# A change to a kernel

A Trainium2 kernel in Tile. Each change is traced through the code before it is run; then its result is given, and at the end why.

## The inputs

From the reference program:

~~~python
D_MODEL = 1024
BATCH = 1
SEQ = 256
DEPTH = 1
GRID_W = 64
N_MEM = 256
EPS = 1e-6
ATT_HEADS = 8
ATT_KV_HEADS = 2
ATT_HEAD_DIM = 64
ATT_WIDTH = ATT_HEADS * ATT_HEAD_DIM
KV_WIDTH = ATT_KV_HEADS * ATT_HEAD_DIM
ROPE_THETA = 10000.0
Q_BLOCK = 128
SGU_GROUPS = 4
SGU_WIDTH = 512
SGU_GROUP_CH = SGU_WIDTH // SGU_GROUPS
SGU_CHUNK = 128
IN_COLS = ATT_WIDTH + 2 * KV_WIDTH + 2 * SGU_WIDTH + 2 * D_MODEL
X_HEADS = 4
X_HEAD_DIM = 128
X_WIDTH = X_HEADS * X_HEAD_DIM
N_GROUPS = 4
EXPERTS_PER_GROUP = 4
N_EXPERTS = N_GROUPS * EXPERTS_PER_GROUP
TOP_K = 2
D_EXPERT = 512
DEPTH_2 = 2
N_MIXERS = 4
HEADS_PER_GROUP = 4
GROUP_WIDTH = D_MODEL // N_MIXERS
HD = GROUP_WIDTH // HEADS_PER_GROUP
MIX_WIDTH = N_MIXERS * GROUP_WIDTH
NSA_HEADS = HEADS_PER_GROUP
NSA_CMP_LEN = 32
NSA_CMP_STRIDE = 16
NSA_CMP_HIDDEN = 4 * HD
NSA_SEL_LEN = 64
NSA_TOPK = 16
NSA_WINDOW = 512
DIFF_HEADS = HEADS_PER_GROUP
DIFF_QK_DIM = HD // 2
DIFF_V_DIM = HD
GLA_HEADS = HEADS_PER_GROUP
HG_DK = HD
def setup_inputs(seed=0):
    out = dict(first_inputs(seed))
    for name, value in second_inputs(seed + 1).items():
        if name != "x":
            out[name + "_2"] = value
    return out
def setup_inputs(seed=0):
    import zlib
    import numpy as np
    out = dict(_drawn_inputs(seed))
    spreads = {}
    factors = {'nsa_qk_gain_2': 3.591,
     'diff_qk_gain_2': 3.562,
     'gla_norm_2': 2.947,
     'hgrn_norm_2': 3.634,
     'ple_norm_2': 19.249,
     'diff_lambda_2': 2.776,
     'diff_norm_2': 4.055}
    for name, (base, spread) in spreads.items():
        noise = np.random.default_rng([zlib.crc32(name.encode()), seed]).standard_normal(out[name].shape)
        drawn = base * np.exp(spread * noise) if base else spread * noise
        out[name] = __import__('jax').numpy.asarray(drawn.astype(out[name].dtype))
    for name, factor in factors.items():
        out[name] = (out[name] * factor).astype(out[name].dtype)
    return out
~~~

## The kernel

This version passes the check below. Parts that the changes do not touch are left out, as marked.

~~~python
import math
from contextlib import ExitStack, contextmanager
from functools import partial
from types import SimpleNamespace
import numpy as np
import concourse.bass as bass
import concourse.tile as tile
from concourse import mybir
from concourse._compat import with_exitstack
F32 = mybir.dt.float32
F32R = mybir.dt.float32r
BF16 = mybir.dt.bfloat16
I32 = mybir.dt.int32
U32 = mybir.dt.uint32
AF = mybir.ActivationFunctionType
ALU = mybir.AluOpType
AX = mybir.AxisListType
PSUM = bass.MemoryType.PSUM
S = 256
D = 1024
NEG = -1e30
EPS = 1e-6
def _cols(w, width):
    k, n = w.shape
    return w.reshape(k // 128, 128, n // width, width).transpose(2, 1, 0, 3)
def _rows(w, rows):
    k, n = w.shape
    return w.reshape(k // (128 * rows), rows, 128, n).transpose(0, 2, 1, 3)
def _gcol(g):
    return g.reshape(-1, 128).T
def _constants():
    f = np.float32
# ... lines 33 to 39 stand in the diff
    c["uincl"] = (r[:, None] <= r[None, :]).astype(f)
    c["causal"] = np.where(r[None, :] <= r[:, None], f(0), f(NEG))
    c["slots"] = np.broadcast_to(np.arange(128, dtype=f) - 1000, (128, 128))
    c["lower"] = np.broadcast_to(np.tri(8, k=-1, dtype=f).reshape(1, 64), (128, 64))
    for lv in (1, 2, 4, 8, 16):
        same = (r[:, None] // (2 * lv)) == (r[None, :] // (2 * lv))
        m = same & ((r[:, None] // lv) % 2 == 0) & ((r[None, :] // lv) % 2 == 1)
        c[f"lev{lv}"] = m.astype(f)[:, (r // lv) % 2 == 1]
    rows = S // 64
    row_ids = np.repeat(np.arange(rows), 64).astype(f)
    col_ids = np.tile(np.arange(64), rows).astype(f)
    inv = (f(10000.0) ** (-np.arange(16, dtype=f) / f(16))).astype(f)
    ang = np.concatenate([row_ids[:, None] * inv, col_ids[:, None] * inv], -1).astype(f)
    cc, ss = np.cos(ang), np.sin(ang)
    c["cos"] = np.repeat(cc, 2, 1).reshape(2, 128, 64).transpose(1, 0, 2).reshape(128, 128)
    sg = np.stack([-ss, ss], -1).reshape(S, 64)
    c["sin"] = sg.reshape(2, 128, 64).transpose(1, 0, 2).reshape(128, 128)
    n = np.arange(15)
    ok = (n[None, :] * 16 + 31) <= np.arange(S)[:, None]
    okp = np.zeros((2, 128, 16), f)
    okp[:, :, :15] = ok.reshape(2, 128, 15)
    c["cmpok"] = okp.transpose(1, 0, 2).reshape(128, 32)
    bb = np.full((2, 128, 16), NEG, f)
    bb[:, :, :15] = np.where(ok, f(0), f(NEG)).reshape(2, 128, 15)
    c["cmpbias"] = bb.transpose(1, 0, 2).reshape(128, 32)
    return c
_CONSTS = _constants()
_COFF = {}
_n = 0
for _k, _v in _CONSTS.items():
    _COFF[_k] = (_n, _v.shape[1])
    _n += _v.shape[1]
_CW = _n
_ROWS1 = [("g_q", 64), ("g_k", 64), ("ln_g", 512), ("ln_b", 512), ("b_s", 512), ("b_rg", 4), ("b_re", 16)]
_ROWS2 = [("b_gate", 128), ("lambda", 128)]
_IN2 = [256, 64, 64, 64, 64, 64, 64, 12, 256, 256, 256, 128, 128, 256, 16, 256, 256, 256, 256, 256]
def _offs(spec):
    o, n = {}, 0
    for k, w in spec:
        o[k] = (n, w)
        n += w
    return o, n
_R1, _R1W = _offs(_ROWS1)
_R2, _R2W = _offs(_ROWS2)
_ORDER1 = (
    "mn ck0 ck1 cv0 cv1 xn q0 q1 q2 tb ro v0 v1 ln u0 u1 tq h0 h1 g0 h2 h3 g1 h4 h5 g2 h6 h7 g3 s0 s1 "
    "g4 g5 g6 g7 m0 m1 m2 m3 m4 m5 m6 m7 a0 a1 a2 a3 b0 b1 b2 b3 cn cq0 ch0 ch1 cq1 ch2 ch3 ce0 ce1")
_ORDER2 = (
    "si di0 di1 gi nr sn ga dn s0 qk lq su l s1 s2 l64 c0 l32 dv l16 s3 d0 lv0 d1 d2 og0 c1 l8 l4 lv1 l2 og1 "
    "c2 l1 d3 l128 do c3 l0 m0 m1 lo m2 a0 e0 m3 a1 a2 b0 e1 b1 a3 e2 b2 e3 b3")
# ... lines 90 to 92 left out
_QPERM = np.concatenate([np.arange(h * 64, h * 64 + 64) for p in range(4) for h in (p, p + 4)])
def _layout(i):
    a = {}
    cat = np.concatenate
    a["x"] = i["x"].reshape(2, 128, D).transpose(1, 0, 2)
    a["mem"] = i["mem"].reshape(2, 128, D).transpose(1, 0, 2)
    a["consts"] = cat([np.asarray(v, np.float32) for v in _CONSTS.values()], 1)
# ... lines 100 to 107 left out
    q, k, v, su, sv, ga, gb = np.split(w, [512, 640, 768, 1280, 1792, 2816], axis=1)
# ... lines 109 to 117 left out
    gu = np.stack([i["w_gate"][0], i["w_up"][0]], 1).reshape(16, 2, 2, 4, 128, 512)
    a["w_gu1"] = gu.transpose(0, 1, 2, 4, 3, 5)
    a["w_d1"] = i["w_down"][0].reshape(16, 4, 128, 2, 512).transpose(0, 3, 2, 1, 4)
    for l in range(2):
        off = np.cumsum([0] + _IN2)
# ... lines 123 to 132 left out
        a[f"gc_{l}"] = np.stack([np.tile(g[0], 2), np.tile(g[2], 2), np.tile(g[3], 2), np.tile(g[1], 2),
                                 np.tile(dg[0], 4), np.tile(dg[1], 4)], 1)
        a[f"norms_{l}"] = cat([np.tile(i["diff_norm_2"][l], 4), np.tile(i["gla_norm_2"][l], 4),
                               np.tile(i["hgrn_norm_2"][l], 4)]).reshape(1, -1)
# ... lines 137 to 146 left out
    gu = np.stack([i["moe_w_gate_2"][0], i["moe_w_up_2"][0]], 1).reshape(8, 2, 2, 4, 128, 7, 512)
    a["w_gu2"] = gu.transpose(0, 5, 1, 2, 4, 3, 6)
    a["w_d2"] = i["moe_w_down_2"][0].reshape(8, 7, 2, 2, 128, D).transpose(0, 1, 2, 4, 3, 5)
    a["lb"] = i["hgrn_lb_logits_2"].reshape(1, 512)
    return {k: np.ascontiguousarray(v) for k, v in a.items()}
# ... lines 152 to 158 left out
class _Tiles:
    def __init__(self, early, first, rest):
        self.early, self.first, self.rest = early, first, rest
    def tile(self, shape, dt, name, tag=None, **k):
        return (self.first if (tag or name) in self.early else self.rest).tile(shape, dt, name=name, tag=tag or name, **k)
class _Prog:
    def __init__(self, ctx, tc, io, dump):
        self.tc, self.nc, self.io, self.dump_to = tc, tc.nc, io, dump
# ... lines 167 to 175 left out
        self.sp = None
# ... lines 177 to 180 left out
        self.psC = _Banks(*ones)
# ... lines 182 to 185 left out
        self.ident = self.c("ident")
# ... lines 187 to 189 left out
        self.side = []
# ... lines 191 to 196 left out
        self.mm_ins = None
# ... lines 198 to 201 left out
    def phase(self, name, hl, raw=0, early=(), whole=False, **counts):
        self.counts = counts
        with ExitStack() as ctx:
            pool = lambda n, bufs: ctx.enter_context(self.tc.tile_pool(name=name + n, bufs=bufs))
            first, dead = self.raws, early and pool("_e", 2)
            if raw:
                self.raws = [pool("_r", raw)] * raw + first
# ... lines 209 to 215 left out
            self.raws, self.hl = first, self.hls
        self.sp = None
    def c(self, name):
        o, w = _COFF[name]
        return self.consts[:, o:o + w]
# ... lines 221 to 224 left out
        return self.sp.tile([128, 2048], dt, name=name, tag="t8", bufs=self.counts["t8"])
# ... lines 226 to 228 left out
        return self.sp.tile(shape, dt, name=name, tag=tag, bufs=self.counts[tag])
    def bank(self, pool, name):
        return pool.take(name)
# ... lines 232 to 242 left out
    def load_halves(self, ap):
        ap = ap.rearrange("p k c -> p (k c)")
        pool = self.raws[self.turn_of % len(self.raws)]
        if pool is not self.hls[0] or self.turn_of == len(self.raws) and self.once:
            w = self.load(ap)
            return w[:, :1024], w[:, 1024:]
        self.turn_of += 1
        w = [pool.tile([128, 1024], F32R, name=n).bitcast(F32) for n in ("wh", "wl")]
        for i in range(2):
            self.nc.sync.dma_start(w[i], ap[:, i * 1024:(i + 1) * 1024])
        return w
    def load_ahead(self, *aps):
        for ap in aps:
            w = self.base.tile([128, 2048], F32, name="raw")
            self.nc.sync.dma_start(w[:, :ap.shape[1]], ap)
            self.ahead.append(w)
    def split(self, src):
# ... lines 260 to 265 left out
        hi = nc.scalar.copy(wh, src)
        lo = nc.vector.tensor_tensor(wl, src, wh.bitcast(F32), op=ALU.subtract)
# ... lines 268 to 279 left out
    def behind(self, ins, last):
        for i, to in zip(ins, last):
# ... lines 282 to 285 left out
    def mm3(self, out, lhs, rhs, first, last):
        nc = self.nc
        nc.tensor.matmul(out, lhs[0], rhs[1], start=first, stop=False)
        nc.tensor.matmul(out, lhs[1], rhs[0], start=False, stop=False)
        self.mm_ins = nc.tensor.matmul(out, lhs[0], rhs[0], start=False, stop=last)
    def warm(self, n):
        ps = self.bank(self.psC, "ps_w")
        for _ in range(n):
            ins = self.nc.tensor.matmul(ps, self.still, self.still[:, None, :].to_broadcast([128, 4, 128]), start=True, stop=True)
            self.behind((ins,), (self.mm_ins,))
# ... lines 296 to 316 left out
    def zero(self, t, to=0.0):
# ... lines 318 to 329 left out
    def scale_by(self, x, rs):
        nc = self.nc
        xs = self.t8("xs").rearrange("p (t d) -> p t d", t=2)
        for c in range(2):
            sl = slice(c * 512, (c + 1) * 512)
            for t in range(2):
                nc.vector.tensor_scalar(xs[:, t, sl], x[:, t, sl], rs[:, t:t + 1], None, op0=ALU.mult)
        return xs
# ... lines 338 to 355 left out
    def split_evac(self, hi, lo, src, scale=None):
        nc = self.nc
        if scale is None:
            return nc.scalar.copy(hi, src), nc.vector.tensor_tensor(lo, src, hi.bitcast(F32), op=ALU.subtract)
        return (nc.scalar.activation(hi, src, AF.Identity, scale=scale),
                nc.vector.scalar_tensor_tensor(lo, src, scale, hi.bitcast(F32), op0=ALU.mult, op1=ALU.subtract))
    def transposed(self, xs, gain, pool=None, tag="t8"):
# ... lines 363 to 365 left out
        for k2 in range(4):
            ps = self.bank(pool, "ps_tr").rearrange("p (k t) -> p k t", k=2)
            for k in range(2):
                for t in range(2):
                    nc.tensor.transpose(ps[:, k, t * 128:(t + 1) * 128],
                                        xs[:, t, (2 * k2 + k) * 128:(2 * k2 + k + 1) * 128], self.ident)
            for k in range(2):
                kk = 2 * k2 + k
                ins = self.split_evac(hi[:, kk], lo[:, kk], ps[:, k], gain[:, kk:kk + 1])
        self.gates, self.tr_ins = [()] * 2 + [ins] * 8, ins
        return hi, lo
    def part_out(self, w, ps, xt, k0, n, g, first, last):
        nc = self.nc
        for t in range(2):
            for k in range(n):
                self.mm3(ps[:, t], [a[:, k0 + k, t * 128:(t + 1) * 128] for a in xt],
                         [a[:, k * 256:(k + 1) * 256] for a in w], first and k + t == 0, last and t == 1 and k + 1 == n)
        if last:
            xs = self.x[:, :, g * 256:(g + 1) * 256]
            nc.vector.tensor_tensor(xs, xs, ps, op=ALU.add)
            self.squares(g, 4)
    def turned(self, src, name, pool):
        ps = self.bank(pool, name).rearrange("p (c t) -> p c t", c=2)
        for c in range(2):
            for t in range(2):
                self.nc.tensor.transpose(ps[:, c, t * 128:(t + 1) * 128], src(c, t), self.ident)
        return ps
    def attend(self, sc):
# ... lines 394 to 403 left out
        ps = self.turned(lambda c, t: pr[:, t, c * 128:(c + 1) * 128], "ps_p", self.psS)
        p_t = self.sp.tile([128, 2, 256], F32, name="p_t", bufs=4)
        nc.scalar.copy(p_t, ps)
        return p_t
    def mixer1(self):
        nc, io = self.nc, self.io
# ... lines 410 to 431 left out
        def cross_k(g):
            if g == 0:
                v.ck_t = self.t4("ck_t", [128, 4, 256])
            nc.scalar.copy(v.ck_t[:, 2 * g:2 * g + 2], cols_of(v.mt, io["w_ckv"][g], "ps_ck"))
        def cross_v(g):
            if g == 0:
                v.cv = self.t4("cv", [128, 2, 512])
            nc.scalar.copy(v.cv[:, :, g * 256:(g + 1) * 256], rows_of(v.mt, io["w_ckv"][2 + g], "ps_cv"))
# ... lines 440 to 455 left out
        def qkv(g):
# ... lines 457 to 459 left out
            if g < 2:
                nc.scalar.copy(v.qk[:, :, g * 256:(g + 1) * 256], ps)
            else:
                nc.scalar.copy(v.qk[:, :, 512:640], ps[:, :, :128])
                nc.scalar.copy(v.v, ps[:, :, 128:])
# ... lines 465 to 511 left out
        def turn_qk():
# ... lines 513 to 516 left out
            for t in range(2):
                nc.tensor.transpose(ps[:, t * 128:(t + 1) * 128], qk[:, t, 512:640], self.ident)
# ... lines 519 to 523 left out
        def head(h):
# ... lines 525 to 535 left out
            for k in range(2):
                for i, a in enumerate((v.p_t, p_t)):
                    sl = slice(64 * i, 64 * i + 64)
                    nc.tensor.matmul(o[sl], v.v[:, k, sl], a[:, k], start=k == 0, stop=k == 1)
            self.split_evac(v.ot[0][:, p], v.ot[1][:, p], o)
        def unit_mix(g2):
# ... lines 542 to 555 left out
            sl = slice(2 * g2, 2 * g2 + 2)
            nc.vector.tensor_tensor(tmp, tmp, v.u_t[:, sl], op=ALU.mult)
            self.split_evac(v.st[0][:, sl], v.st[1][:, sl], tmp)
# ... lines 559 to 578 left out
        def out(g, i):
            if i == 0:
# ... lines 581 to 583 left out
                v.out.append((w, self.bank(self.psA, "ps_r").rearrange("p (t c) -> p t c", t=2)))
# ... lines 585 to 594 left out
        def cross_head(h):
# ... lines 596 to 602 left out
            self.split_evac(v.ot[0][:, h], v.ot[1][:, h], o)
        def cross_out(i):
# ... lines 605 to 607 left out
            for g in range(2):
                w = self.split(v.wc[g][:, i * 1024:(i + 1) * 1024])
                for t in range(2):
# ... lines 611 to 613 left out
                    if i == 1:
                        xs = self.x[:, t, g * 512:(g + 1) * 512]
                        nc.vector.tensor_tensor(xs, xs, v.pc[g][t], op=ALU.add)
                        self.squares(g, 2, (t,))
        steps = dict(mn=mem_norm, xn=norm, ln=unit_norm, tb=tables, ro=rotate, tq=turn_qk, cn=cross_norm)
        def many(name, n, f):
            for i in range(n):
                steps[f"{name}{i}"] = partial(f, i)
# ... lines 622 to 629 left out
    def load_consts(self):
        nc, io = self.nc, self.io
        o, w = _COFF["ident"]
        nc.sync.dma_start(self.ident, io["consts"][:, o:o + w])
        nc.sync.dma_start(self.gcols, io["gcols"].rearrange("p (n k) -> p n k", k=8))
    def load_x(self):
        nc, io = self.nc, self.io
        nc.sync.dma_start(self.x, io["x"])
        o, w = _COFF["ident"]
# ... lines 639 to 657 left out
    def fill(self, n=1):
        for _ in range(n):
            if self.side:
                self.side.pop(0)()
    def before(self, v):
# ... lines 663 to 668 left out
        nc.vector.tensor_tensor(eq, other, own, op=ALU.is_equal)
# ... lines 670 to 692 left out
    def ranks(self, mask, n):
        nc = self.nc
        ps = self.bank(self.psC, "ps_rk")[:, :2 * n].rearrange("p (t n) -> p t n", t=2)
        before = self.c("before").bitcast(BF16)
# ... lines 697 to 699 left out
        rk = self.small("ranks", 2, n)
        nc.vector.scalar_tensor_tensor(rk, mask, -1000.0, ps, op0=ALU.mult, op1=ALU.add)
        return rk
    def split_rows(self, rs):
# ... lines 704 to 706 left out
        for t in range(2):
            for c in range(2):
                sl = slice(c * 512, (c + 1) * 512)
# ... lines 710 to 712 left out
        def low(t, c, last=None):
            sl = slice(c * 512, (c + 1) * 512)
            ins = nc.vector.scalar_tensor_tensor(l[:, t, sl], self.x[:, t, sl], rs[:, t:t + 1], h[:, t, sl].bitcast(F32),
                                                 op0=ALU.mult, op1=ALU.subtract)
            self.behind((ins,), (last,))
# ... lines 718 to 722 left out
    def overflow_flag(self, mask, n, rows):
        nc = self.nc
        ps = self.bank(self.psC, "ps_ct")[:, :n]
        for t in range(2):
            nc.tensor.matmul(ps, self.c("before").bitcast(BF16)[:, 128:], mask[:, t], start=t == 0, stop=t == 1)
        m = self.small("cnt", 1)
        nc.vector.tensor_reduce(m, ps, axis=AX.X, op=ALU.max)
# ... lines 730 to 732 left out
    def overflow(self, flag, parts, gain, comb, rk, n, rows, nf, gu, down):
        nc, tc = self.nc, self.tc
        over = self.small("over", 2, n)
        nc.vector.scalar_tensor_tensor(over, rk, rows - 1000.5, comb, op0=ALU.is_gt, op1=ALU.mult)
        some = nc.values_load(flag[0:1, 0:1])
        raws, self.raws, ahead, self.ahead = self.raws, [r for r in self.raws if r not in (self.base, self.hls[0])], self.ahead, []
        with tc.If(some > 0):
            idr = self.sp.tile([128, 128], F32R, name="idr", bufs=1)
            nc.vector.tensor_copy(idr, self.ident)
            xt = self.t8("xo").rearrange("p (k t) -> p k t", k=8)
            for k in range(8):
                ps = self.bank(self.psC, "ps_xo")[:, :256]
                for t in range(2):
                    for h in range(2):
                        nc.tensor.matmul(ps[:, t * 128:(t + 1) * 128], parts[h][:, t, k * 128:(k + 1) * 128], idr,
# ... lines 748 to 752 left out
            with tc.For_i(0, n, 1) as e:
# ... lines 754 to 756 left out
                for f in range(nf):
                    acc = []
                    for a, pool in ((0, self.psB), (1, self.psC)):
                        self.turn_of = 0
                        w = [self.load(gu(e, f, a, c)).rearrange("p (k c) -> p k c", k=4) for c in range(2)]
# ... lines 762 to 766 left out
                        acc.append(pss)
                    ht = self.t8("hto")[:, :1024].rearrange("p (k t) -> p k t", k=4)
                    for m in range(2):
                        sl = slice(2 * m, 2 * m + 2)
                        nc.scalar.activation(ht[:, sl], acc[0][m], AF.Silu)
                        nc.vector.tensor_tensor(ht[:, sl], ht[:, sl], acc[1][m], op=ALU.mult)
                    for c in range(2):
                        w = self.load(down(e, f, c))
                        for q, k, h, r in self.down_parts(w, nf, c):
                            for t in range(2):
                                nc.tensor.matmul(y[2 * t + h], ht[:, k, t * 128:(t + 1) * 128], r,
                                                 start=f == 0 and k == 0, stop=f == nf - 1 and k == 3)
                for t in range(2):
                    for c in range(2):
                        xo = self.x[:, t, c * 512:(c + 1) * 512]
                        nc.vector.scalar_tensor_tensor(xo, y[2 * t + c], oc[:, t:t + 1], xo, op0=ALU.mult, op1=ALU.add)
            for c in range(2):
                self.squares(c, 2)
        self.raws, self.ahead = raws, ahead
    def down_parts(self, w, nf, c):
        for q in range(4):
            part = w[:, q * 512:(q + 1) * 512]
            yield (q, q, c, part) if nf == 1 else (q, 2 * c + q // 2, q % 2, part)
    def moe1(self):
        nc, io = self.nc, self.io
        gain = self.gcols[:, 3]
        rs = self.rstd_x()
        self.once = [self.t8("x_t")]
        ps = self.logits(gain, self.w_r[0], 20, self.once[0])
        lg = self.small("lg", 2, 20)
        for t in range(2):
            nc.vector.scalar_tensor_tensor(lg[:, t], ps[:, t], rs[:, t:t + 1], self.b_r, op0=ALU.mult, op1=ALU.add)
        parts, low, rows = self.split_rows(rs)
        low(0, 0), low(0, 1)
        r = self.before(lg.rearrange("p t (s n) -> p (t s) n", n=4)).rearrange("p (t s) n -> p t s n", t=2)
        sh = [128, 2, 4, 4]
        sel = self.small("sel", 2, 4)
        selb = sel[:, :, :, None].to_broadcast(sh)
        mask = self.sp.tile([128, 2, 16], BF16, name="mask", bufs=1)
        groups = lambda a: a.rearrange("p t (g e) -> p t g e", g=4)
        nc.vector.tensor_scalar(sel, r[:, :, 0], 0.5, None, op0=ALU.is_lt)
        for t in range(2):
            ins = nc.vector.scalar_tensor_tensor(groups(mask)[:, t], r[:, t, 1:], 1.5, selb[:, t], op0=ALU.is_lt, op1=ALU.mult)
        low(1, 0, ins)
        rk = self.ranks(mask, 16)
        full, es, m4 = self.small("full", 2, 4, 4), self.small("es", 2, 4), self.small("m4", 2, 4)
        for a, o in ((groups(lg[:, :, 4:]), es), (groups(mask), m4)):
            nc.vector.tensor_tensor(full, a, selb, op=ALU.mult)
            nc.vector.tensor_reduce(o, full.rearrange("p t g e -> p t e g"), axis=AX.X, op=ALU.add)
        gv = self.shares("grp_s", self.exps("grp", lg[:, :, :4], 4), 4)
        w4 = self.top2(es, 4, m4)
        nc.vector.tensor_tensor(w4, w4, gv[:, :, None].to_broadcast([128, 2, 4]), op=ALU.mult)
        comb = self.small("comb", 2, 16)
# ... lines 820 to 913 stand in the diff
                nc.vector.tensor_tensor(xs, xs, y[2 * t + c], op=ALU.add)
                self.squares(c, 2, (t,))
        w = io["w_in2_0"].rearrange("g p k c -> g p (k c)")
        self.load_ahead(io["g_final"].broadcast_to([128, D]), w[3], w[4], w[5])
        self.overflow(flag, parts, gain, comb, rk, 16, 64, 1,
                      lambda e, f, a, c: io["w_gu1"][bass.ds(e, 1), a, c].rearrange("o p k c -> (o p) (k c)"),
                      lambda e, f, c: io["w_d1"][bass.ds(e, 1), c].rearrange("o p k c -> (o p) (k c)"))
        self.dump("x3", self.x)
    def norm2(self, l, gain):
        nc = self.nc
        if not self.first_norm:
            self.warm(16)
            return self.transposed(self.rms_x(), gain)
        self.first_norm, x = False, self.x
        self.warm(16)
        g = self.load(self.io["g_final"].broadcast_to([128, D]), D)
        ss = self.sum_x()
        rs, rq = (self.sp.tile([128, 2], F32, name="rs") for _ in range(2))
        self.rsqrt(rs, ss, 1.0 / D, EPS, 2)
        for c in range(2):
            for t in range(2):
                sl = slice(c * 512, (c + 1) * 512)
                nc.vector.tensor_tensor(x[:, t, sl], x[:, t, sl], g[:, sl], op=ALU.mult)
                nc.scalar.activation(self.junk[:, :512], x[:, t, sl], AF.Square, accum_out=self.ss[:, t, c:c + 1])
        su = self.sp.tile([128, 2], F32, name="ss")
        nc.vector.tensor_reduce(su, self.ss[:, :, :2], axis=AX.X, op=ALU.add)
        nc.vector.tensor_tensor(rq, rs, rs, op=ALU.mult)
        nc.vector.tensor_tensor(su, su, rq, op=ALU.mult)
        self.rsqrt(rq, su, 1.0 / D, EPS, 2)
        nc.vector.tensor_tensor(rq, rq, rs, op=ALU.mult)
        xs = self.scale_by(x, rq)
        xt = self.transposed(xs, gain)
        for c in range(2):
            for t in range(2):
                sl = slice(c * 512, (c + 1) * 512)
                nc.gpsimd.tensor_scalar(x[:, t, sl], x[:, t, sl], rs[:, t:t + 1], None, op0=ALU.mult)
        return xt
    def head_rstd(self, name, x, d, pool=True):
        nc = self.nc
        n = x.shape[2]
        r = self.sp.tile([128, 2, n // d], F32, name=name, bufs=1)
        for t in range(2):
            sq = self.sp.tile([128, 512], F32, name="hsq", tag="pr", bufs=3)
            nc.scalar.activation(sq[:, :n], x[:, t], AF.Square)
            nc.vector.tensor_reduce(r[:, t], sq[:, :n].rearrange("p (h d) -> p h d", d=d), axis=AX.X, op=ALU.add)
        f = r.rearrange("p t h -> p (t h)")
        self.rsqrt(f, f, 1.0 / d, EPS, 2 * n // d, pool)
        return r
    def mixer2(self, l):
        nc, io = self.nc, self.io
# ... lines 964 to 992 left out
        turned = partial(self.turned, pool=self.psS)
# ... lines 994 to 1001 left out
        def sparse_in():
            v.qn, v.vsw = self.tn("qn", "qn", [128, 2, 384]), one("vsw", 2, 128)
            nc.scalar.copy(v.qn[:, :, :256], rows_of(3, "ps_nq"))
            ps = rows_of(4, "ps_nk")
            nc.scalar.copy(v.qn[:, :, 256:], ps[:, :, :128])
            nc.scalar.copy(v.vsw, ps[:, :, 128:])
# ... lines 1008 to 1023 left out
        def sparse(h):
            pt = self.sparse_head(v.q_t, v.k_t, v.ng, h)
            if h % 2 == 0:
                v.pt = pt
                return
            vs = [[v.vsw[:, :, b * 64:(b + 1) * 64]] * 2 for b in range(2)]
            nc.scalar.copy(o_s[:, h // 2], self.pair_out((v.pt, pt), vs))
        def diff_in(g):
            if g == 0:
                v.dqk = self.tn("f4", "dqk", [128, 2, 512])
            nc.scalar.copy(v.dqk[:, :, g * 256:(g + 1) * 256], rows_of(5 + g, "ps_dqk"))
        def diff_norm():
# ... lines 1036 to 1040 left out
            for g, o in enumerate((v.dq_t, v.dk_t)):
                ps = turned(lambda c, t: dqk[:, t, g * 256 + c * 128:g * 256 + (c + 1) * 128], "ps_dt")
                nc.scalar.activation(o, ps, AF.Identity, scale=gc[:, 5:6] if g else gq[:, 1:2])
        def diff_v():
            v.dv = one("dv", 2, 256)
            nc.scalar.copy(v.dv, rows_of(7, "ps_dv"))
        def diff(h):
            if h == 0:
                v.diff = self.diff_head(l, v.dq_t, v.dk_t, row("lambda"))
            pt = v.diff(h)
            if h % 2 == 0:
                v.pd = pt
                return
            vs = [v.dv[:, :, n * 64:(n + 1) * 64] for n in (h - 1, h)]
            nc.scalar.copy(v.od[:, h // 2], self.pair_out((v.pd, pt), (vs, vs)))
        def narrow():
# ... lines 1057 to 1062 left out
            for j in range(2):
                nc.vector.tensor_copy(v.k2[:64, j], ps[64 * j:64 * j + 64, 0])
                nc.scalar.copy(v.k2[64:, j, :255], ps[64 * j:64 * j + 64, 0, 1:])
            v.sm = self.sp.tile([28, 256], F32, name="sm", bufs=1)
            nc.vector.tensor_copy(v.sm, ps[:28, 1])
        def gate_in():
            v.zz = self.tn("g3", "zz", [128, 2, 384])
            nc.scalar.copy(v.zz[:, :, :256], rows_of(0, "ps_rf"))
        def gates():
# ... lines 1072 to 1077 left out
            for t in range(2):
                nc.tensor.transpose(ps2[:, t * 32:t * 32 + 28], v.sm[:, t * 128:(t + 1) * 128], self.ident[:28, :28])
# ... lines 1080 to 1117 left out
        def linear_qk():
# ... lines 1119 to 1121 left out
            nc.scalar.copy(v.kt[:, 2], ps[:, 1])
        def linear_q():
            nc.scalar.copy(v.qt[:, :2], cols_of(2, "ps_rq"))
        def sums():
            b = one("gb", 3, 256)
            ps = self.bank(self.psL, "ps_kh").rearrange("p (c t) -> p c t", c=2)
            for c in range(2):
                for t in range(2):
                    nc.tensor.transpose(ps[:, c, t * 128:(t + 1) * 128], v.kh[:, t, c * 128:(c + 1) * 128], self.ident)
            nc.scalar.copy(v.kt[:, :2], ps)
            for c0, c1 in ((0, 2), (2, 3)):
# ... lines 1133 to 1137 left out
                nc.scalar.copy(b[:, c0:c1], ps[:, :c1 - c0])
            v.level = self.linear_attention(v.qt, v.kt, b)
        def linear_v(g):
            if g == 0:
                v.vv = self.tn("f4", "vv", [128, 2, 512])
            nc.scalar.copy(v.vv[:, :, g * 256:(g + 1) * 256], rows_of(8 + g, "ps_vv"))
# ... lines 1144 to 1172 left out
        def to_mix(c2):
# ... lines 1174 to 1181 left out
            sl = slice(2 * c2, 2 * c2 + 2)
            self.split_evac(v.mix[0][:, sl], v.mix[1][:, sl], ps)
        def out(g, m):
# ... lines 1185 to 1188 left out
            w, bank, parts, n = v.out[g]
            if m // 2 not in parts:
                parts[m // 2] = self.split(w[:, m // 2 * 1024:(m // 2 + 1) * 1024])
            self.part_out([a[:, m % 2 * 512:] for a in parts[m // 2]], bank, v.mix, 2 * m, 4 if m == 2 else 2, g, n == 0, n == 2)
# ... lines 1193 to 1195 left out
        for n in range(4):
            steps[f"s{n}"], steps[f"d{n}"] = partial(sparse, n), partial(diff, n)
            steps[f"c{n}"], steps[f"m{n}"] = partial(compress, n), partial(to_mix, n)
            steps[f"a{n}"], steps[f"e{n}"], steps[f"b{n}"] = (partial(out, n, m) for m in range(3))
        for n in range(2):
            steps[f"di{n}"], steps[f"lv{n}"], steps[f"og{n}"] = partial(diff_in, n), partial(linear_v, n), partial(out_gate, n)
# ... lines 1202 to 1208 left out
    def linear_attention(self, qt, kt, b):
# ... lines 1210 to 1212 left out
        for _ in range(2):
# ... lines 1214 to 1219 left out
            zs.append((zg, zh))
            xk.append(x)
        def fill_z(z, e, lv, first=False):
            sl = slice(0, lv) if first else slice(lv, 2 * lv)
# ... lines 1224 to 1227 left out
            for h in range(4):
                p = slice(32 * h, 32 * h + 32)
# ... lines 1230 to 1234 left out
            for h in range(2):
                p = slice(64 * h, 64 * h + 64)
# ... lines 1237 to 1241 left out
        def scores(x, z, i):
            js = slice(i * 128, i * 128 + 128)
# ... lines 1244 to 1248 left out
        turn = [0]
        def level(lv, vv=None, out=None):
            if lv is None:
                for par in range(2):
                    z = zs[par]
                    fill_z(z, None, 1, par == 0)
                    for i in range(2):
                        nc.vector.tensor_tensor(at[:, :, 2 * i, par::2], scores(kt, z, i),
                                                self.ident[:, None, par::2].to_broadcast([128, 8, 64]), op=ALU.mult)
                return
            if lv == 0:
                for c in range(2):
# ... lines 1261 to 1266 left out
                    nc.scalar.copy(out[:, 2 * c:2 * c + 2], ps)
                return
            z, x = zs[turn[0] % 2], xk[turn[0] % 2]
            turn[0] += 1
# ... lines 1271 to 1283 left out
            if lv == 128:
                ps = self.bank(self.psL, "ps_lg").rearrange("p (h t) -> p h t", h=4)
                nc.tensor.matmul(ps, x[:, 2, :128], z[0].rearrange("p h i t -> p h (i t)"), start=True, stop=True)
                nc.scalar.copy(at[:, :4, 1], ps)
# ... lines 1288 to 1291 left out
                nc.scalar.copy(at[:, 4:, 1], ps)
# ... lines 1293 to 1296 left out
            for i in range(2):
                ps = scores(x, z, i).rearrange("p h (n s) -> p h n s", s=lv)
                if lv >= 32:
                    for n in range(64 // lv):
                        r = slice(2 * n * lv, 2 * n * lv + lv)
                        nc.scalar.copy(at[r, :, 2 * i, (2 * n + 1) * lv:(2 * n + 2) * lv], ps[r, :, n])
# ... lines 1303 to 1306 left out
    def compressed(self, l, k2, pos, cw2, gc, q_t, ng, out):
        nc, io = self.nc, self.io
        ps = self.bank(self.psD, "ps_ch").rearrange("p (j c) -> p j c", j=2)
# ... lines 1310 to 1322 left out
        nc.scalar.copy(hid, ps)
# ... lines 1324 to 1326 left out
        ps = self.bank(self.psD, "ps_cht")[:, :128].rearrange("p (j c n) -> p j c n", j=2, c=2)
# ... lines 1328 to 1338 left out
        ps = self.bank(self.psD, "ps_cc")
# ... lines 1340 to 1345 left out
        for h in range(4):
            nc.scalar.copy(vc[32 * h:32 * h + 32, h], ps[32 * h:32 * h + 32, 64:128])
# ... lines 1348 to 1356 left out
        ps = self.bank(self.psD, "ps_kct")
        nc.tensor.transpose(ps[:, :15], kc.rearrange("p a d -> p (a d)"), self.ident[:15, :15])
        for a in range(2):
            r = slice(64 * a, 64 * a + 64)
# ... lines 1361 to 1364 left out
        ps = self.bank(self.psD, "ps_cs")[:, :128].rearrange("p (t h n) -> p t h n", t=2, h=4)
# ... lines 1366 to 1383 left out
        ps = self.bank(self.psD, "ps_pc")
        for t in range(2):
            nc.tensor.transpose(ps[:, t * 128:(t + 1) * 128], pc[:, t].rearrange("p h n -> p (h n)"), self.ident)
        pct = self.sp.tile([128, 256], F32, name="pct", bufs=1)
        nc.scalar.copy(pct, ps[:, :256])
        ps = self.bank(self.psD, "ps_co").rearrange("p (c t) -> p c t", c=2)
        for c in range(2):
            nc.tensor.matmul(ps[:, c], vc[:, 2 * c:2 * c + 2].rearrange("p h d -> p (h d)"), pct, start=True, stop=True)
        nc.vector.tensor_tensor(out, out, ps, op=ALU.add)
# ... lines 1393 to 1401 left out
    def sparse_head(self, q_t, k_t, ng, h):
        nc = self.nc
        c, hp = h // 2, slice(64 * (h % 2), 64 * (h % 2) + 64)
        causal = self.c("causal")[:, None, :].to_broadcast([128, 2, 128])
        pts = self.sp.tile([128, 2, 3, 128], F32, name="npt", tag="pt", bufs=3)
# ... lines 1407 to 1409 left out
        for t in range(2):
# ... lines 1411 to 1418 left out
            prs.append(pr)
# ... lines 1420 to 1425 left out
        for br in range(2):
            ps = self.bank(self.psS, "ps_np").rearrange("p (n t) -> p n t", n=4)
            for n, (t, k) in enumerate(((0, 0), (1, 0), (1, 1))):
                nc.tensor.transpose(ps[:, n], prs[t][:, br, k * 128:(k + 1) * 128], self.ident)
            nc.scalar.copy(pts[:, br], ps[:, :3])
        return pts
    def diff_head(self, l, q_t, k_t, lam):
# ... lines 1433 to 1443 left out
        def head(h):
# ... lines 1445 to 1447 left out
            for c in range(2):
                g = 2 * h + c
                u, r = g // 4, slice(32 * (g % 4), 32 * (g % 4) + 32)
# ... lines 1451 to 1457 left out
                for t in range(2):
                    sl = slice(t * 128, t * 128 + 128 * (t + 1))
# ... lines 1460 to 1462 left out
                prs.append(pr)
            nc.vector.reciprocal(sm, sm)
            nc.vector.tensor_scalar(sm[:, 2:], sm[:, 2:], nlam, None, op0=ALU.mult)
            pts = self.sp.tile([128, 2, 3, 128], F32, name="dpt", tag="pt", bufs=3)
            for c in range(2):
# ... lines 1468 to 1471 left out
                for n in range(3):
                    nc.tensor.transpose(ps[:, n], p[:, n * 128:(n + 1) * 128], self.ident)
                nc.scalar.copy(pts[:, c], ps[:, :3])
            return pts
        return head
    def ple_rows(self, l):
        nc, io = self.nc, self.io
# ... lines 1479 to 1482 left out
        for t in range(2):
            for c in range(2):
# ... lines 1485 to 1488 left out
                nc.scalar.copy(pp[:, t, c * 512:(c + 1) * 512], ps)
        return pp
    def ple(self, l, pp=None):
        nc, io = self.nc, self.io
        if l == 0:
            self.warm(16)
        xs = self.rms_x()
        pp = pp or self.ple_rows(l)
        xt = self.transposed(xs, self.gcols[:, 6 + 3 * l])
        for g in range(4):
# ... lines 1499 to 1502 left out
            sl = slice(g * 256, (g + 1) * 256)
# ... lines 1504 to 1512 left out
    def ffn(self):
        nc, io = self.nc, self.io
        xs = self.rms_x()
        pp = self.ple_rows(0)
        xt = self.transposed(xs, self.gcols[:, 5])
        y = [self.bank(self.psA, "ps_fy") for _ in range(4)]
        for j in range(14):
# ... lines 1520 to 1523 left out
            for m in range(2):
# ... lines 1525 to 1528 left out
                nc.scalar.activation(sg, ps[:, 0], AF.Silu)
                nc.vector.tensor_tensor(sg, sg, ps[:, 1], op=ALU.mult)
                nc.scalar.copy(hh[:, m], sg)
# ... lines 1532 to 1538 left out
        for t in range(2):
            for c in range(2):
                xs = self.x[:, t, c * 512:(c + 1) * 512]
                nc.vector.tensor_tensor(xs, xs, y[2 * t + c], op=ALU.add)
# ... lines 1543 to 1545 left out
    def moe2(self):
        nc, io = self.nc, self.io
# ... lines 1548 to 1550 left out
        ps = self.logits(gain, self.w_r[1], 8, self.once[1])
        lg = self.small("lg", 2, 8)
        nc.vector.tensor_tensor(lg, ps, rs[:, :, None].to_broadcast([128, 2, 8]), op=ALU.mult)
        parts, low, rows = self.split_rows(rs)
# ... lines 1555 to 1558 left out
        rk = self.ranks(mask, 8)
        comb = self.top2(lg, 8, mask)
        st = {}
        def places(g):
            oh = self.sp.tile([128, 2, 2, 128], F32R, name="oh", bufs=1)
            ins = nc.vector.tensor_tensor(oh, self.c("slots")[:, None, None, :].to_broadcast([128, 2, 2, 128]),
                                    rk[:, :, 2 * g:2 * g + 2, None].to_broadcast([128, 2, 2, 128]), op=ALU.is_equal)
            if g:
                self.behind((ins,), self.last_ev[1:])
            st["oh", g] = oh
            st["xe", g] = [self.t8("xe" + n, F32R).rearrange("p (k s) -> p k s", k=8) for n in "hl"]
            return ins
        def gather(g, k):
            oh, xe = st["oh", g], st["xe", g]
            ps = self.bank(self.psC if g else self.psG, "ps_ga")[:, :256]
            for n, (t, h) in enumerate((t, h) for t in range(2) for h in range(2)):
                nc.tensor.matmul(ps, parts[h][:, t, k * 128:(k + 1) * 128], oh[:, t].rearrange("p e s -> p (e s)"),
                                 start=n == 0, stop=n == 3)
            return self.split_evac(xe[0][:, k], xe[1][:, k], ps, gain[:, k:k + 1])
        def turn(e):
            ps = self.bank(self.psC, "ps_oh")
            for t in range(2):
                nc.tensor.transpose(ps[:, t * 128:(t + 1) * 128], st["oh", e // 2][:, t, e % 2].bitcast(F32), self.ident)
            oht = self.sp.tile([128, 256], F32R, name="oht", bufs=1)
            nc.scalar.copy(oht, ps[:, :256])
            st["oht", e] = oht
        def up(e, f):
            xe = st["xe", e // 2]
            es = slice(e % 2 * 128, e % 2 * 128 + 128)
            gu = []
            for a in range(2):
                ps = self.bank(self.psA, "ps_gu")
                for c in range(2):
                    w = self.weights(io["w_gu2"][e, f, a, c], 4)
                    for k in range(4):
                        self.mm3(ps, [p[:, 4 * c + k, es] for p in xe], w(k), c + k == 0,
                                 c == 1 and k == 3)
                    if 2 * a + c == 1:
                        turn_h(7 * e + f - 1)
                    self.fill()
                gu.append(ps)
            h = self.sp.tile([128, 512], F32, name="he", bufs=1)
            nc.scalar.activation(h, gu[0], AF.Silu)
            nc.vector.tensor_tensor(h, h, gu[1], op=ALU.mult)
            st["h", e, f] = h
        def turn_h(n):
# ... lines 1605 to 1607 left out
            ps = self.bank(self.psC, "ps_ht")
            for k in range(4):
                nc.tensor.transpose(ps[:, k * 128:(k + 1) * 128], h[:, k * 128:(k + 1) * 128], self.ident)
            ht = [self.sp.tile([128, 4, 128], F32R, name="ht" + n) for n in "hl"]
            self.split_evac(ht[0].rearrange("p k s -> p (k s)"), ht[1].rearrange("p k s -> p (k s)"), ps)
            st["ht", n] = ht
        def down(e, f):
            if f == 0:
                st["yd", e] = [self.bank(self.psB, "ps_yd") for _ in range(2)]
            yd, ht = st["yd", e], st["ht", 7 * e + f]
            for c in range(2):
                w = self.weights(io["w_d2"][e, f, c], 2)
                for k in range(2):
                    for n in range(2):
                        self.mm3(yd[n], [p[:, 2 * c + k] for p in ht], w(k, n * 512, (n + 1) * 512),
                                 f + c + k == 0, f == 6 and c + k == 2)
            if f == 6:
                st["o", e] = []
                for c in range(2):
                    o = [self.sp.tile([128, 512], F32R, name="oe" + n, tag="oe", bufs=3) for n in "hl"]
                    self.split_evac(o[0], o[1], yd[c])
                    st["o", e].append(o)
        def scatter(e, c, t):
            ps = self.bank(self.psC, "ps_sc")
            for n in range(2):
                self.mm_ins = nc.tensor.matmul(ps, st["oht", e][:, t * 128:(t + 1) * 128], st["o", e][c][n], start=n == 0, stop=n == 1)
            xo = self.x[:, t, c * 512:(c + 1) * 512]
            add = nc.vector.scalar_tensor_tensor(xo, ps, comb[:, t, e:e + 1], xo, op0=ALU.mult, op1=ALU.add)
            if e == 7:
                st["last"] = self.squares(c, 2, (t,)), add
        self.gate_splits(rows, low(1, 1, places(0)), [gather(0, k) for k in range(8)])
        flag = self.overflow_flag(mask, 8, 128)
        for n in range(57):
            e, f = divmod(n, 7)
            if n < 56:
                if f == 2:
                    self.side.append(partial(turn, e))
                if e % 2 == 1 and e < 7 and f == 3:
                    places(e // 2 + 1)
                    self.side += [partial(gather, e // 2 + 1, k) for k in range(8)]
                up(e, f)
            else:
                turn_h(55)
            if n > 0:
                down(*divmod(n - 1, 7))
                if f == 0:
                    self.side += [partial(scatter, e - 1, c, t) for c in range(2) for t in range(2)]
        self.fill(99)
        self.gates = [(), st["last"], st["last"]]
        flat = lambda a: a.rearrange("p k c -> p (k c)")
        self.load_ahead(flat(io["p_t_1"]), flat(io["w_pp_1"]), flat(io["w_ple_1"][0]), flat(io["w_ple_1"][1]))
        self.overflow(flag, parts, gain, comb, rk, 8, 128, 7,
# ... lines 1660 to 1663 left out
def tile_two_blocks(ctx, tc, io, out, dump=None, start=None):
# ... lines 1665 to 1692 left out
def kernel(**inputs):
# ... lines 1694 to 1697 left out
    arrays, io = {}, {}
    for name, a in _layout({k: np.asarray(v) for k, v in inputs.items()}).items():
        arrays[f"in_{name}"] = a
        io[name] = nc.dram_tensor(f"in_{name}", a.shape, mybir.dt.from_np(a.dtype), kind="ExternalInput").ap()
# ... lines 1702 to 1706 left out
~~~

## The check

Each version is built for the chip and then run in the instruction-level simulator with its race detector on. The run must end, and the outputs must be finite and agree with the reference within bounds. A version can fail by a data race, a semaphore race, a deadlock, NaN or inf, wrong values, a read of memory that it has not written, or a refusal by the build. The simulator fills memory that was never written with NaN and refuses most reads of bytes that still belong to an earlier tile. Tile gives a tile its slot at its first write; tiles of one tag take their slots in the order in which the code first writes them, while other ready work may be reordered; a deadlock over slots is found when the kernel is built.

## Change 1, to the kernel above

~~~diff
--- before.py
+++ after.py
@@ -33,7 +33,6 @@
     r = np.arange(128)
     c = {}
     c["ident"] = np.eye(128, dtype=f)
-    c["fold"] = np.eye(64, dtype=f)[r % 64]
     c["fold32"] = np.eye(32, dtype=f)[r % 32]
     ones = np.concatenate([r[:, None] < r[None, :], np.ones((128, 128), bool)], 1)
     c["before"] = np.where(ones, np.uint16(0x3F80), np.uint16(0)).view(f)
@@ -820,94 +819,98 @@
         nc.vector.tensor_tensor(groups(comb), w4[:, :, None, :].to_broadcast(sh), groups(mask), op=ALU.mult)
         self.dump("comb", comb)
         y = [self.bank(self.psA, "ps_y") for _ in range(4)]
-        fold = self.c("fold")
         st = {}
         def places(g):
-            oh = self.sp.tile([128, 2, 4, 2, 64], F32R, name="oh")
-            for t in range(2):
-                nc.vector.tensor_tensor(oh[:, t], self.c("slots")[:, None, None, :64].to_broadcast([128, 4, 2, 64]),
-                                        rk[:, t, 4 * g:4 * g + 4, None, None].to_broadcast([128, 4, 2, 64]), op=ALU.is_equal)
+            oh = self.sp.tile([128, 2, 4, 64], F32R, name="oh")
+            for t in range(2):
+                nc.vector.tensor_tensor(oh[:, t], self.c("slots")[:, None, :64].to_broadcast([128, 4, 64]),
+                                        rk[:, t, 4 * g:4 * g + 4, None].to_broadcast([128, 4, 64]), op=ALU.is_equal)
             st["oh", g] = oh
             st["xe", g] = self.t8("xe").rearrange("p (k e s) -> p k e s", k=8, e=4)
         def gather(g, k):
             oh, xe = st["oh", g], st["xe", g]
             ps = self.bank(self.psC if g else self.psG, "ps_ga")[:, :256].rearrange("p (e s) -> p e s", e=4)
             for n, (t, h) in enumerate((t, h) for t in range(2) for h in range(2)):
-                nc.tensor.matmul(ps, parts[h][:, t, k * 128:(k + 1) * 128], oh[:, t, :, 0], start=n == 0, stop=n == 3)
+                nc.tensor.matmul(ps, parts[h][:, t, k * 128:(k + 1) * 128], oh[:, t], start=n == 0, stop=n == 3)
             if k % 2:
                 nc.vector.tensor_scalar(xe[:, k], ps, gain[:, k:k + 1], None, op0=ALU.mult)
             else:
                 nc.scalar.activation(xe[:, k], ps, AF.Identity, scale=gain[:, k:k + 1])
-        def turn(e):
-            oh = st["oh", e // 4]
+        def turn(j):
+            oh = st["oh", j // 2][:, :, 2 * (j % 2):2 * (j % 2) + 2].rearrange("p t e s -> p t (e s)").bitcast(F32)
             ps = self.bank(self.psC, "ps_oh")
             for t in range(2):
-                nc.tensor.transpose(ps[:, t * 128:(t + 1) * 128], oh[:, t, e % 4].bitcast(F32), self.ident)
-            for t in range(2):
-                nc.tensor.matmul(ps[:, 256:257], oh[:, t, e % 4].bitcast(F32), comb[:, t, e:e + 1], start=t == 0, stop=t == 1)
-            oht = self.sp.tile([128, 256], F32R, name="oht", bufs=4)
-            cw = self.sp.tile([128, 1], F32, name="cw", bufs=4)
+                nc.tensor.transpose(ps[:, t * 128:(t + 1) * 128], oh[:, t], self.ident)
+            for t in range(2):
+                nc.tensor.matmul(ps[:, 256:258], oh[:, t], comb[:, t, 2 * j:2 * j + 2], start=t == 0, stop=t == 1)
+            oht = self.sp.tile([128, 256], F32R, name="oht", bufs=3)
+            cw = self.sp.tile([128, 1], F32, name="cw", bufs=3)
             nc.scalar.copy(oht, ps[:, :256])
-            nc.scalar.copy(cw, ps[:, 256:257])
-            st["oht", e] = oht, cw
-        def halves(ps, x, ap, first=True, last=True):
-            w = self.load_halves(ap)
+            for b in range(2):
+                r = slice(64 * b, 64 * b + 64)
+                nc.scalar.copy(cw[r], ps[r, 256 + b:257 + b])
+            st["oht", j] = oht, cw
+        def products(ps, xs, aps, first=True, last=True):
+            ws = [self.load_halves(ap) for ap in aps]
             for k in range(4):
-                nc.tensor.matmul(ps[64 * (k % 2):64 * (k % 2) + 64], x[:, k], w[k // 2][:, k % 2 * 512:(k % 2 + 1) * 512], start=first and k < 2, stop=last and k > 1)
-        def up(e, a):
-            xe = st["xe", e // 4]
+                for b in range(2):
+                    nc.tensor.matmul(ps[64 * b:64 * b + 64], xs(k, b), ws[b][k // 2][:, k % 2 * 512:(k % 2 + 1) * 512],
+                                     start=first and k == 0, stop=last and k == 3)
+        def up(j, a):
+            xe = st["xe", j // 2]
             ps = self.bank(self.psB, "ps_gu")
             for c in range(2):
-                halves(ps, xe[:, 4 * c:4 * c + 4, e % 4], io["w_gu1"][e, a, c], c == 0, c == 1)
-                self.fill()
-            sb = self.sp.tile([128, 512], F32, name="gu_sb", bufs=3)
-            nc.scalar.copy(sb, ps)
-            st["gu", e, a] = sb
-        def hidden(e):
-            pt = self.bank(self.psC, "ps_gt").rearrange("p (a f s) -> p a f s", a=2, f=4)
-            for a in range(2):
-                for f in range(4):
-                    nc.tensor.matmul(pt[:, a, f], st["gu", e, a][:, f * 128:(f + 1) * 128], fold, start=True, stop=True)
-            ht = self.sp.tile([128, 4, 64], F32, name="ht")
-            nc.scalar.activation(ht, pt[:, 0], AF.Silu)
-            nc.vector.tensor_tensor(ht, ht, pt[:, 1], op=ALU.mult)
-            st["ht", e] = ht
-        def down(e):
+                products(ps, lambda k, b: xe[:, 4 * c + k, 2 * (j % 2) + b], [io["w_gu1"][2 * j + b, a, c] for b in range(2)],
+                         c == 0, c == 1)
+                self.fill(2)
+            if a == 0:
+                st["h", j] = self.sp.tile([128, 512], F32, name="gu_sb")
+                nc.scalar.activation(st["h", j], ps, AF.Silu)
+            else:
+                nc.vector.tensor_tensor(st["h", j], st["h", j], ps, op=ALU.mult)
+        def hidden(j):
+            pt = self.bank(self.psC, "ps_gt")
+            for f in range(4):
+                nc.tensor.transpose(pt[:, f * 128:(f + 1) * 128], st["h", j][:, f * 128:(f + 1) * 128], self.ident)
+            ht = self.sp.tile([128, 4, 128], F32, name="ht")
+            nc.scalar.copy(ht.rearrange("p f s -> p (f s)"), pt)
+            st["ht", j] = ht
+        def down(j):
+            ht = st["ht", j]
             for c in range(2):
                 ps = self.bank(self.psC, "ps_d")
-                halves(ps, st["ht", e], io["w_d1"][e, c])
+                products(ps, lambda k, b: ht[:, k, 64 * b:64 * b + 64], [io["w_d1"][2 * j + b, c] for b in range(2)])
                 o = [self.sp.tile([128, 512], F32R, name="oe" + n) for n in "hl"]
-                self.split_evac(o[0], o[1], ps, st["oht", e][1])
-                st["o", e, c] = o
-        def scatter(e):
+                self.split_evac(o[0], o[1], ps, st["oht", j][1])
+                st["o", j, c] = o
+        def scatter(j):
             for c in range(2):
                 for t in range(2):
-                    for n, o in enumerate(st["o", e, c]):
-                        self.mm_ins = nc.tensor.matmul(y[2 * t + c], st["oht", e][0][:, t * 128:(t + 1) * 128], o,
-                                         start=e + n == 0, stop=e == 15 and n + 1 == len(st["o", e, c]))
+                    for n, o in enumerate(st["o", j, c]):
+                        self.mm_ins = nc.tensor.matmul(y[2 * t + c], st["oht", j][0][:, t * 128:(t + 1) * 128], o,
+                                                       start=j + n == 0, stop=j == 7 and n == 1)
         low(1, 1)
         places(0)
         for k in range(8):
             gather(0, k)
         flag = self.overflow_flag(mask, 16, 64)
-        def second(e):
-            up(e, 1)
-            self.side.append(partial(turn, e))
-            if e == 15:
+        def second(j):
+            up(j, 1)
+            self.side.append(partial(turn, j))
+            if j == 7:
                 self.fill(99)
-            if e < 12:
-                if e % 4 == 0:
-                    places(e // 4 + 1)
-                self.side += [partial(gather, e // 4 + 1, k) for k in range(8) if k // 3 == e % 4]
-        def first(e):
-            if e % 4 == 3:
+            if j < 6 and j % 2 == 0:
+                places(j // 2 + 1)
+                self.side += [partial(gather, j // 2 + 1, k) for k in range(8)]
+        def first(j):
+            if j % 2 == 0:
                 self.fill(99)
-            up(e, 0)
+            up(j, 0)
         parts_of = {"u": first, "v": second, "h": hidden, "d": down, "s": scatter}
-        for e in range(18):
+        for j in range(10):
             for n, lag in _TURN:
-                if 0 <= e - lag < 16:
-                    parts_of[n](e - lag)
+                if 0 <= j - lag < 8:
+                    parts_of[n](j - lag)
         for t in range(2):
             for c in range(2):
                 xs = self.x[:, t, c * 512:(c + 1) * 512]
~~~

### Trace

1. The hunks in order.
- Constants: the 64-column `fold` goes; `_COFF` and `_CW` are rebuilt from the dict.
- `places`: `oh` shrinks from `[128,2,4,2,64]` to `[128,2,4,64]` F32R.
- `gather`: the moving operand becomes `oh[:, t]`.
- `turn(j)`: two experts per transpose; the product goes to PSUM columns 256:258; `oht` and `cw` go from 4 bufs to 3; `cw` is filled by two copies.
- `products`: two `load_halves` per call; each expert owns 64 output partitions.
- `up`: Silu straight into `gu_sb`, then multiply in place; `fill(2)`.
- `hidden`: four transposes, and `ht` becomes `[128,4,128]`.
- `down`, `scatter`: indexed by pair.
- Driver: 8 pairs in `range(10)`.

2. Constants. Does a printed line still name `fold`? The only printed read was `fold = self.c("fold")`, removed with its sole user, `hidden`. `ident` keeps offset 0. The host array and the offsets both come from `_CONSTS`, so later constants move together by 64 fp32 columns, keeping 4-byte alignment for the `before` bitcast. The remaining load lines are left out.

3. `places` and `gather`. `slots[:, None, :64]` broadcasts to `[128,4,64]`, and `rk[:, t, 4g:4g+4, None]` to the same shape; the output `oh[:, t]` has that shape. The gather's moving operand is 256 contiguous columns and its output is `[128,4,64]` in 256 columns of one bank. Stationary and moving operands are both split F32R parts as before. Closed by the shapes.

4. `turn`. For j=0 the slice takes experts 0 and 1, for j=3 experts 2 and 3 of group 1 (6 and 7), for j=7 experts 2 and 3 of group 3 (14 and 15). After the rearrange, `oh[:, t]` is `[128 tokens, 128 (b,s)]`; its transpose puts row 64b+s against tokens. The weight product is `[128,2]`: column b is right only on rows 64b to 64b+63. The copies take `ps[r, 256 + b:257 + b]` into `cw[r]`, exactly that diagonal, at start partitions 0 and 64, and together cover all 128 rows before `split_evac` reads them.

5. Do the start flags in that bank harm anything? The Trainium skill's PSUM page says `first_mm` clears bits over the bank and the quadrants written, and leaves data. The transposes do not accumulate later. For the product, t=0 starts, sets the bits of columns 256:258, and t=1 follows directly and adds. No other start falls between them, so the sum holds.

6. `products`. Two groups are open in one bank: b=0 on partitions 0 to 63, b=1 on 64 to 127. For c=0, k=0 both have `start=first and k == 0`. Would b=1's start wipe b=0's partial sum? The zero region covers only quadrants written: 0 and 1 against 2 and 3, so the groups are independent. For c=1 `first` is false and all eight matmuls add; k=3 stops. Both use K=128, so row tiles do not differ. The `fill(2)` between c=0 and c=1 takes gathers and turns to `psC`, not to the held `psB` bank.

7. Weight indexing. `w_gu1` is `[e,a,c,p,k,512]`; call c pairs `ws[b]` chunk k with `xe[:, 4c+k, 2(j%2)+b]`, contraction chunk 4c+k. `w_d1` is `[e,c,p,k,512]`, and chunk k pairs with `ht[:, k, 64b:64b+64]`. `ws[b][k // 2]` with `k % 2 * 512` picks the right 512 columns from the 1024-wide halves. Experts are 2j+b in both, matching `turn`.

8. Can two simultaneous loads run out of raw slots? Each call needs two loads at once, where the old one needed one. The pool choice cycles by `self.turn_of % len(self.raws)`, and `[pool("_r", raw)] * raw` gives a pool as many entries as buffers. Two loads of one call that fall on that pool are live together, so they get different slots. The counts for the `hls` pool and the base entries are left out. Total loads stay 8×(8+4)=96, as 16×(4+2), so later turns keep their phase. Not closed for the unseen pools, but no cycle is shown.

9. `up` and `hidden`. Previously each half of the partitions carried half of k and had to be folded before Silu. Now `ps` holds the complete gate sum for each pair row, so Silu may be applied directly. The multiply has one PSUM input and one SBUF input, legal for VectorE. `hidden` transposes four 128x128 blocks into 512 fp32 columns, one bank; `ht[:, f, 64b+s]` has channels on partitions. The ScalarE copy writes all of `ht`.

10. Slots of `gu_sb`, now the pool default rather than 3. Old code wrote two tiles per expert with three bufs, so `hidden(e)` likely came before the second tile of e+1; at most two pair tiles are then live. `norm2` keeps `rs` and `rq`, two default tiles of one name, live together; that points to a default of at least 2, although `phase`'s line is left out.

11. Slots of `oht` and `cw`. The old loop `range(18)` for 16 experts limits lags to 2, so `scatter(j)` is written by trip j+2. `turn(j+3)` is only queued by `second(j+3)`, trip j+3 or later. Slot reuse for j=3 follows `scatter(0)`; for j=7 it follows `scatter(4)`. Three bufs suffice.

12. Is `st["oht", j]` present when `down(j)` runs? `_TURN` is left out, so the order is tested with u and v in one trip. `second(0)` queues turn(0) and 8 gathers. `first(1)` pops turn(0) and three gathers, `second(1)` pops four and queues turn(1) behind one gather. `first(2)` calls `fill(99)` and pops both before reading `xe` group 1. The same repeats at j=2..5. turn(6) goes in `first(7)`'s first fill, and turn(7) goes in `fill(99)` of `second(7)`. Each turn comes no later, relative to its pair, than the old scheme's `first(e+1)`. With v one trip behind u, `first(2)` still empties group 1's gathers.

13. `xe` and `oh` reuse. `places(2)` comes at `second(2)`, after `up(1,1)` last read group 0 and after turn(1) read `oh` 0. The old point was e=4, the same place. The `t8` demand is unchanged.

14. `down` and `scatter`. `o` row 64b+s is scaled by its own `cw`; `oht` row 64b+s carries that slot's token, so one 128-row contraction sums both experts. `start=j + n == 0` fires once per y bank, and `stop` at j=7, n=1. Unfilled slots have zero columns in `oh`, so they yield zeros, not NaN.

15. Space. Per buffer `oh` drops 2 KiB and `ht` rises 1 KiB; `oht` loses one 1 KiB buffer, and the constants shrink by 256 bytes. With two default bufs `gu_sb` also loses one. No growth is indicated.

16. Weighing. No certain fault was found; the residual risk lies in the unseen pool counts and `_TURN`. The riskiest access is the pair of interleaved accumulation groups in one bank, closed by `ps[64 * b:64 * b + 64]` keeping them in different quadrants. The forecast is that the version will pass.

Verdict before the run: it passes the check (chance of passing: 87 in 100).

### Result

The version passed the check. It also gave the right result on a Trainium2 chip.

## Why change 1 passed

A near version read memory that it had not written, or went out of bounds:

~~~text
RuntimeError: Attempt to read data for sbuf tensor xe_2793 (id: 322) accessed memory that's potentially conflicting with
  - wl_2498 (line 264, id: 280)
~~~

From that version to this one:

~~~diff
--- before.py
+++ after.py
@@ -900,10 +900,9 @@
             if j == 7:
                 self.fill(99)
-            if j < 6:
-                if j % 2 == 0:
-                    places(j // 2 + 1)
-                self.side += [partial(gather, j // 2 + 1, k) for k in range(8) if k // 5 == j % 2]
+            if j < 6 and j % 2 == 0:
+                places(j // 2 + 1)
+                self.side += [partial(gather, j // 2 + 1, k) for k in range(8)]
         def first(j):
-            if j % 2 == 1:
+            if j % 2 == 0:
                 self.fill(99)
             up(j, 0)
~~~

The easiest break is the timing of the queued gathers that write `xe`. In this version `second(0)` calls `places(1)` and queues all eight gathers of group 1 behind `turn(0)`. `first(2)` then runs `self.fill(99)` under `if j % 2 == 0:` before `up(2, 0)` makes the first read of that group. So every `xe[:, k]` is written before it is read.

The near version queued only `k // 5 == j % 2`: five gathers after pair 0 and three after pair 1, and it flushed at odd `j`. Pair 2 opens group 1, so no flush stood between the last three gathers and `up(2, 0)`. With u and v in one trip, `fill(2)` between `c == 0` and `c == 1` takes `turn(1)` and gather 5. The products at `c == 1` then reach chunks 6 and 7 unwritten. The message names a read of `xe_2793` over bytes of `wl_2498`, which fits a slot not yet filled; it names neither chunk nor pair, so the exact read is likely, not shown.

The deciding rule comes from the check's statement and the message: most reads of bytes still belonging to an earlier tile are refused, as this one was. The order comes from the code.

The trace in hindsight. The forecast was right. Step 12 decided it: its count, `turn(0)` and three gathers at `first(1)`, four at `second(1)`, one gather and `turn(1)` left for `fill(99)` in `first(2)`, recounts correctly, and it covers the access where the near version failed. Step 16 ranks the two accumulation groups as riskiest; step 6 closes them by quadrant.

One remark is false: step 3 calls both gather operands split F32R parts, but only the stationary `parts[h]` are a split pair; the moving `oh` is one unsplit 0/1 tile from `is_equal`. The shapes that step 3 checks, and the forecast, do not depend on it.

Step 8 (pool counts), step 10 (default count of `gu_sb`) and steps 11 to 13 (`_TURN`, the count of `oh`) rested partly on left-out lines. The pass settles those doubts for this build, the unprinted constant loads of step 2 included, and the right result on the chip settles the outcome there for that run.

To carry over. When work from a deferred queue is regrouped, find the first reader of each tile that the queue writes, and check that its pop or the flush comes before that reader in program order, counting the pops between.
